# A change to a kernel

A Trainium2 kernel in raw Bass. Each change is traced through the code before it is run; then its result is given, and at the end why.

## The inputs

From the reference program:

~~~python
D_MODEL = 1024
BATCH = 1
SEQ = 1024
DEPTH = 1
HEAD_DIM = 64
D_MIX = D_MODEL
N_HEADS_A = 8
N_HEADS_B = 8
WIDTH_A = N_HEADS_A * HEAD_DIM
WIDTH_B = N_HEADS_B * HEAD_DIM
ROT_DIM = HEAD_DIM // 4
ROPE_THETA = 500000.0
DILATED_PATTERNS = ((128, 1), (512, 4), (2048, 16))
WIN_BLOCK = 128
KV_LATENT = 128
IDX_HEADS = 4
IDX_DIM = 64
TOPK_MAX = 256
Q_BLOCK = 128
EPS = 1e-6
IN_SPLITS = (WIDTH_A, WIDTH_A, WIDTH_A, WIDTH_A,
             WIDTH_B, KV_LATENT, WIDTH_B,
             IDX_HEADS * IDX_DIM, IDX_DIM, IDX_HEADS)
D_IN = sum(IN_SPLITS)
kernel_name = "hybrid_dilated_window_dsa_parallel_heads"
_drawn_inputs = setup_inputs
def setup_inputs(seed: int = 0) -> dict:
    key = jax.random.key(seed)
    ks = jax.random.split(key, 12)
    x = jax.random.normal(ks[0], (BATCH, SEQ, D_MODEL), jnp.float32)
    start = jax.random.randint(ks[1], (BATCH, 1), 0, 4096, dtype=jnp.int32)
    positions = (start + jnp.arange(SEQ, dtype=jnp.int32)[None, :]).astype(jnp.int32)
    def gain(k, n):
        return 1.0 + 0.01 * jax.random.normal(k, (DEPTH, n), jnp.float32)
    return {
        "x": x,
        "positions": positions,
        "norm_in_gain": gain(ks[2], D_MODEL),
        "w_in": jax.random.normal(ks[3], (DEPTH, D_MODEL, D_IN), jnp.float32) * D_MODEL ** -0.5,
        "kv_norm_gain": gain(ks[4], KV_LATENT),
        "w_uk": jax.random.normal(ks[5], (DEPTH, KV_LATENT, HEAD_DIM), jnp.float32) * KV_LATENT ** -0.5,
        "w_uv": jax.random.normal(ks[6], (DEPTH, N_HEADS_B, KV_LATENT, HEAD_DIM), jnp.float32) * KV_LATENT ** -0.5,
        "idx_k_norm_gain": gain(ks[7], IDX_DIM),
        "branch_norm_gain_a": gain(ks[8], WIDTH_A),
        "branch_norm_gain_b": gain(ks[9], WIDTH_B),
        "w_out": jax.random.normal(ks[10], (DEPTH, D_MIX, D_MODEL), jnp.float32) * D_MIX ** -0.5,
        "final_norm_gain": 1.0 + 0.01 * jax.random.normal(ks[11], (D_MODEL,), jnp.float32),
    }
def setup_inputs(seed=0):
    import zlib
    import numpy as np
    out = dict(_drawn_inputs(seed))
    spreads = {}
    factors = {'kv_norm_gain': 19.118,
     'branch_norm_gain_a': 64.0,
     'branch_norm_gain_b': 64.0,
     'final_norm_gain': 31.992}
    for name, (base, spread) in spreads.items():
        noise = np.random.default_rng([zlib.crc32(name.encode()), seed]).standard_normal(out[name].shape)
        drawn = base * np.exp(spread * noise) if base else spread * noise
        out[name] = __import__('jax').numpy.asarray(drawn.astype(out[name].dtype))
    for name, factor in factors.items():
        out[name] = (out[name] * factor).astype(out[name].dtype)
    return out
~~~

## The kernel

This version passes the check below. Parts that the changes do not touch are left out, as marked.

~~~python
import math
import numpy as np
import concourse.bass as bass
from concourse import mybir
from contextlib import ExitStack
F32 = mybir.dt.float32
F32R = mybir.dt.float32r
BF16 = mybir.dt.bfloat16
I32 = mybir.dt.int32
U8 = mybir.dt.uint8
ALU = mybir.AluOpType
ACT = mybir.ActivationFunctionType
P = 128
SEQ = 1024
D = 1024
HD = 64
HA = HB = 8
WIDTH = HA * HD
# ... lines 19 to 22 left out
EPS = 1e-6
# ... lines 24 to 30 left out
T = SEQ // P
KT = D // P
# ... lines 33 to 35 left out
IDXW = IH * HD + HD + IH + LAT
CH_IDX, CH_QA, CH_KA, CH_VA, CH_QB, CH_ZA, CH_ZB, CH_OUT0, CH_OUT1 = range(9)
NIN = 7
CHUNK_COL = {CH_QA: QA0, CH_KA: KA0, CH_VA: VA0, CH_QB: QB0, CH_ZA: ZA0, CH_ZB: ZB0}
CHUNK_W = [IDXW] + [512] * 8
CI_IQ, CI_IK, CI_IW, CI_CKV = 0, IH * HD, IH * HD + HD, IH * HD + HD + IH
NSTAGE = 3
SPILL = 4
SEL = range(TOPK // P, T)
NSEL = len(SEL)
SOFF = {}
# ... lines 47 to 53 left out
HEADS = HA + HB
UNITS = [(head, t) for head in range(HEADS) for t in TORD]
NU = len(UNITS)
LAG_T, LAG_V = 3, 4
SM_SLOTS, PT_SLOTS = 4, 3
# ... lines 59 to 61 left out
def side_uses(i):
    if i >= NU:
        return []
    head, j = divmod(i, T)
    names = []
    if head == 0 and j < 2:
        names.append(("kbt", j))
    if head + 1 < HEADS and 2 <= j < 2 + len(prep_names(head + 1)):
# ... lines 70 to 75 stand in the diff
    for _h in range(IH):
        _at = (CH_QA * 4 + 1) * KT + 6 + (IH * _i + _h) // 3
        _names = IDX_STEPS.setdefault((_at // (4 * KT), _at // KT % 4, _at % KT), [])
# ... lines 79 to 83 left out
def transpose_uses():
    uses = [(("rows",), "V")]
# ... lines 86 to 90 left out
    uses += [(n, "V") for n in prep_names(0)]
    for i in range(NU + LAG_T):
        uses += [(n, "A" if n[0] == "vb" else "V") for n in side_uses(i)]
# ... lines 94 to 107 stand in the diff
        banks.append(bank)
        before.append(last.get(bank))
        last[bank] = n
    return banks, before
USE_BANK, USE_BEFORE = bank_ring()
def freed(n):
    return sum(e == "A" for _, e in USES[:n + 1]), sum(e == "V" for _, e in USES[:n + 1])
def rounded(n):
    return sum(e == "V" and name[0] not in ("p", "rows") for name, e in USES[:n + 1])
def hybrid_layer(nc, x, positions, norm_in_gain, w_in, kv_norm_gain, w_uk, w_uv, idx_k_norm_gain,
# ... lines 118 to 121 left out
    K = 1024
    def at(name, shape, dt, offset):
        size = int(np.prod(shape[1:])) * mybir.dt.size(dt)
        assert base + offset + size <= limit, (name, base + offset + size, limit)
        return nc.alloc_sbuf_tensor_at(name, shape, dt, offset=base + offset)
    cursor = [0]
    def sb(name, shape, dt=F32):
        o = cursor[0]
        cursor[0] += (int(np.prod(shape[1:])) * mybir.dt.size(dt) + 31) // 32 * 32
        return at(name, shape, dt, o)
    def sem(name):
        return ctx.enter_context(nc.semaphore(name))
    with ctx:
# ... lines 135 to 144 left out
        ms = sb("ms", [P, T])
        rs = sb("rs", [P, T])
        ms_i = sb("ms_i", [P, 2 * T])
# ... lines 148 to 154 stand in the diff
        denom = sb("denom", [P, HEADS, T])
        rden = sb("rden", [P, HEADS, T])
        cnt = sb("cnt", [P, NSEL])
# ... lines 158 to 160 left out
        acc = sb("acc", [P, NSEL], I32)
        mag = sb("mag", [P, NSEL], I32)
        cand = sb("cand", [P, NSEL], I32)
# ... lines 164 to 169 stand in the diff
        whi = at("whi", [P, KT, 512], F32R, o)
        wlo = at("wlo", [P, KT, 512], F32R, o + 16 * K)
        wraw = at("wraw", [P, NSTAGE, 512], F32, o + 32 * K)
        R = o + (32 + 2 * NSTAGE) * K
        uhi = at("uhi", [P, KT, SEQ], F32R, R)
        ulo = at("ulo", [P, KT, SEQ], F32R, R + 32 * K)
# ... lines 176 to 182 left out
        kb = at("kb", [P, T, 2, HD], F32, R + 60 * K)
        Q = R + 64 * K
        xraw = at("xraw", [P, T, D], F32, Q)
# ... lines 186 to 192 stand in the diff
        xsq = at("xsq", [P, 2, D], BF16, S + 17 * K)
        dist = at("dist", [P, SEQ], I32, S)
        resid = at("resid", [P, SEQ], I32, S + 4 * K)
# ... lines 196 to 210 stand in the diff
        posf = at("posf", [T, P], F32, W + 512)
        ang = at("ang", [P, T, HALF], F32, W + K)
        ang2 = at("ang2", [P, T, HALF], F32, W + K + 256)
        turns = at("turns", [P, T, HALF], F32, W + K + 512)
        turni = at("turni", [P, T, HALF], I32, W + K + 768)
# ... lines 216 to 234 stand in the diff
        s_rows = sem("gain_and_positions_in")
        s_small = sem("small_in")
        s_wf = [sem(f"w_first{k}_in") for k in range(KT)]
        s_w = [sem(f"w_in{n}") for n in range(NSTAGE)]
        s_wg = sem("w_times_gain")
        s_whi = sem("w_rounded")
        s_wsplit = sem("w_split")
# ... lines 242 to 246 left out
        s_tr = sem("transposed")
        s_hi = sem("rounded_part")
        s_fa = sem("freed_by_act")
        s_fv = sem("freed_by_dve")
        s_proj = sem("projected")
# ... lines 252 to 272 left out
        s_sc = sem("scores")
        s_mk = sem("masked")
        s_ex = sem("exps")
# ... lines 276 to 289 stand in the diff
        s_hr = sem("h_rstd")
        s_res = sem("result")
        s_out = sem("stored")
        block = ctx.enter_context(nc.Block())
        def w_landing(n):
            c, k = divmod(n, KT)
            if c == 0:
                return wfirst[k // (KT // 2)][:, k % (KT // 2), 0:IDXW], s_wf[k], 32
            m = n - KT
            return wraw[:, m % NSTAGE, :], s_w[m % NSTAGE], 16 * (m // NSTAGE + 1)
        def tbank(name, lanes=slice(0, P)):
            return psum[lanes, USE_BANK[USE_AT[name]], :]
        def mask_of(head, t):
            n = (t + 1) * P
            if head < HA:
                return strip[:, SEQ - n:SEQ]
# ... lines 306 to 311 stand in the diff
        def _(sp):
            def load_w(g):
                c, k = divmod(g, KT)
                if g >= KT + NSTAGE:
                    sp.wait_ge(s_wsplit, g - NSTAGE + 1)
                dst, sw, _ = w_landing(g)
                rows = slice(k * P, (k + 1) * P)
                if c == CH_IDX:
                    sp.dma_start(dst[:, 0:CI_CKV], w_in[0, rows, IQ0:D_IN]).then_inc(sw, 16)
                    sp.dma_start(dst[:, CI_CKV:IDXW], w_in[0, rows, CKV0:CKV0 + LAT]).then_inc(sw, 16)
                elif c < NIN:
                    sp.dma_start(dst, w_in[0, rows, CHUNK_COL[c]:CHUNK_COL[c] + 512]).then_inc(sw, 16)
# ... lines 324 to 329 stand in the diff
            sp.wait_ge(s_x[T - 3], 16)
            sp.dma_start(g_kv[:, :], kv_norm_gain.to_broadcast([P, LAT])).then_inc(s_small, 16)
            sp.dma_start(g_ik[:, :], idx_k_norm_gain.to_broadcast([P, HD])).then_inc(s_small, 16)
            sp.dma_start(uk[:, :], w_uk[0]).then_inc(s_small, 16)
            sp.dma_start(uv[:, :, :], w_uv[0].rearrange("h c d -> c h d")).then_inc(s_small, 16)
            def store_spill(c, t):
                n = (c - CH_QB) * T + t
                if c == CH_QB:
                    sp.wait_ge(s_rope, 2 * T + t + 1)
                    dst = q_dram
                else:
                    sp.wait_ge(s_pev, c * T + t + 1)
                    dst = z_dram[c - CH_ZA]
                sp.dma_start(dst[t], spill[:, n % SPILL, :]).then_inc(s_spill[n % SPILL], 16)
# ... lines 344 to 350 left out
                for t in range(6, T if c >= CH_QB else 0):
                    store_spill(c, t)
            for n in range(SPILL):
# ... lines 354 to 385 stand in the diff
            inv = np.float32(THETA) ** (-np.arange(0, ROT, 2, dtype=np.float32) / np.float32(ROT))
            g.memset(ident[:, :], 0.0).then_inc(s_const, 1)
            g.memset(neg_half[:, :], -0.5).then_inc(s_const, 1)
# ... lines 389 to 399 left out
                            base=TOPK - P, pattern=[[-1, TOPK]], channel_multiplier=1).then_inc(s_const, 1)
            g.iota(dist[:, :], pattern=[[-1, SEQ]], base=(T - 1) * P, channel_multiplier=1).then_inc(s_const, 1)
# ... lines 402 to 409 stand in the diff
            def rstd(dst, src):
                return g.tensor_tensor(dst, src, neg_half[:, 0:src.shape[1]], ALU.pow)
            steps = [0]
            def rope(v, t, heads, done):
# ... lines 414 to 416 left out
                g.tensor_tensor(ropeA[:, 0:heads, :], v[:, :, 0:ROT], c, ALU.mult).then_inc(s_ropei, 1)
                g.tensor_tensor(ropeB[:, 0:heads, :], v[:, :, 0:ROT], s, ALU.mult).then_inc(s_ropei, 1)
                pool.wait_ge(s_ropei, steps[0] + 2)
                g.tensor_tensor(v[:, :, 0:HALF], ropeA[:, 0:heads, 0:HALF], ropeB[:, 0:heads, HALF:ROT],
                                ALU.subtract).then_inc(s_ropei, 1)
                g.tensor_tensor(v[:, :, HALF:ROT], ropeA[:, 0:heads, HALF:ROT], ropeB[:, 0:heads, 0:HALF],
                                ALU.add).then_inc(done[0], 1)
# ... lines 424 to 469 left out
            pool.wait_ge(s_fa, freed(USE_AT[("kb",)])[0])
            for t in range(T):
                rope(kb[:, t, :, :], t, 2, roped_kb)
                if t < 2:
# ... lines 474 to 486 stand in the diff
            def w_high(n):
# ... lines 488 to 505 stand in the diff
            def bank_copy(name, dst):
                act.wait_ge(s_tr, USE_AT[name] + 1)
                a.activation(dst, tbank(name)[:, 0:dst.free_size()], ACT.Copy).then_inc(s_fa, 1)
            def squares(t):
# ... lines 510 to 520 left out
            act.wait_ge(s_fv, freed(USE_AT[("rows",)])[1])
# ... lines 522 to 583 left out
            def side(name):
                kind, head = name[0], name[1]
                if kind == "vb":
                    bank_copy(name, vb[:, head, :])
                    return
# ... lines 589 to 598 stand in the diff
            for name in prep_names(0):
                side(name)
            for i in range(NU + LAG_T):
                for name in side_uses(i):
                    side(name)
                if i >= LAG_T:
                    u = i - LAG_T
                    for n, (b, nb) in enumerate(PT_PARTS[u]):
                        if USES[USE_AT[("p", u, n)]][1] == "A":
                            if u >= PT_SLOTS:
                                act.wait_ge(s_pv, u - PT_SLOTS + 1)
                            bank_copy(("p", u, n), pt[:, u % PT_SLOTS, b * P:(b + nb) * P])
                if i < NU:
                    head, t = UNITS[i]
                    act.wait_ge(s_mk, i + 1)
# ... lines 614 to 640 stand in the diff
            te = nc.tensor
            def bank_free(name):
                before = USE_BEFORE[USE_AT[name]]
                if before is not None:
# ... lines 645 to 647 left out
                    if by_dve:
                        pe.wait_ge(s_fv, by_dve)
            def turn(name, tiles):
                bank_free(name)
                b = tbank(name)
                for j, v in enumerate(tiles):
                    ins = te.matmul(b[0:v.shape[1], j * P:(j + 1) * P], v, ident[:, :], start=True, stop=True,
                                    is_transpose=True)
                ins.then_inc(s_tr, 1)
            def both(v):
                return v.rearrange("p a d -> p (a d)")
            def x_turn(t):
                pe.wait_ge(s_x[t], 16)
                for gg in range(2):
# ... lines 662 to 671 stand in the diff
                        pe.wait_ge(s_wsplit, c * KT + k + 1)
                    for t in (2 * p, 2 * p + 1):
                        dst, cols = proj_bank(c, t), slice(t * P, (t + 1) * P)
                        if k == 0:
                            src_ready(t)
                        te.matmul(dst, uhi[:, k, cols], whi[:, k, 0:w], start=(k == 0), stop=False)
                        te.matmul(dst, uhi[:, k, cols], wlo[:, k, 0:w], start=False, stop=False)
                        ins = te.matmul(dst, ulo[:, k, cols], whi[:, k, 0:w], start=False, stop=(k == KT - 1))
                        if k == KT - 1:
                            ins.then_inc(s_proj, 1)
                        elif p == 3 and t == T - 1:
                            ins.then_inc(s_wused, 1)
                    if c == 0 and (p, k) in X_STEPS:
                        x_turn(X_STEPS[p, k])
                    for name in IDX_STEPS.get((c, p, k), ()):
                        idx_step(name)
            def idx_step(name):
# ... lines 689 to 697 left out
                else:
# ... lines 699 to 701 left out
                    if k0 == 0 and h == 0:
                        pe.wait_ge(s_fv, freed(USE_AT[("iq", t)])[1])
                    if n >= 2:
                        pe.wait_ge(s_rel, n - 1)
                    dst, q = psum[:, 2 + n % 2, 0:w], iqst[:, t % 2, h * P:(h + 1) * P]
                    te.matmul(dst, q, ikhi[:, k0:k0 + w], start=True, stop=False)
# ... lines 708 to 714 stand in the diff
            x_turn(0)
            x_turn(1)
            for c in range(NIN):
                for p in range(4):
                    pair(c, p, lambda t: pe.wait_ge(s_fv, freed(USE_AT[("x", t, 1)])[1]) if c == 0 else None)
            def side(name):
                kind, head = name[0], name[1]
                if kind == "vb":
# ... lines 723 to 728 stand in the diff
                else:
                    if head == HA and kind == "q":
# ... lines 731 to 736 left out
                    cols = slice(head % HA * HD, (head % HA + 1) * HD)
                    turn(name, [src[:, 4 * name[2] + j, cols] for j in range(4)])
            def scores(i):
# ... lines 740 to 743 left out
                if i % T == 0:
                    pe.wait_ge(s_fv, freed(USE_AT[prep_names(head)[-1]])[1])
# ... lines 746 to 748 left out
                for k0 in range(0, n, 512):
                    w = min(512, n - k0)
                    dst = psum[:, 2 + 2 * (i % 2) + k0 // 512, 0:w]
# ... lines 752 to 760 left out
            def values(u):
# ... lines 762 to 768 left out
                cols = slice(head % HA * HD, (head % HA + 1) * HD)
                dst = psum[:, OBANK[head % 2], t * HD:(t + 1) * HD]
                for b in range(t + 1):
                    ins = te.matmul(dst, pt[:, u % PT_SLOTS, b * P:(b + 1) * P], v[:, b, cols],
                                    start=(b == 0), stop=(b == t))
                ins.then_inc(s_pv, 1)
            pe.wait_ge(s_pev, NIN * T)
            pe.wait_ge(s_rel, IH * len(IDX_GROUPS))
            bank_free(("kb",))
            for t in range(T):
                ins = te.matmul(tbank(("kb",))[:, t * HD:(t + 1) * HD], ckvT[:, t * P:(t + 1) * P], uk[:, :],
                                start=True, stop=True)
            ins.then_inc(s_tr, 1)
# ... lines 782 to 784 left out
            for i in range(NU + LAG_V):
                for name in side_uses(i):
                    side(name)
                if i < NU:
                    scores(i)
                if LAG_T <= i < NU + LAG_T:
# ... lines 791 to 811 stand in the diff
            n_steps = [0]
            def step(ins):
                n_steps[0] += 1
                ins.then_inc(s_v, 1)
                dve.wait_ge(s_v, n_steps[0])
# ... lines 817 to 835 stand in the diff
                dve.wait_ge(s_const, 3 + HALF)
                step(v.tensor_tensor(ang[:, :, :], post[:, :].unsqueeze(2).to_broadcast([P, T, HALF]),
                                     freq[:, :].unsqueeze(1).to_broadcast([P, T, HALF]), ALU.mult))
# ... lines 839 to 864 left out
            def strip_end():
                step(v.scalar_tensor_tensor(mult[:, :], dist[:, :], 0.0, mult[:, :], ALU.is_ge, ALU.mult))
                step(v.tensor_scalar(strip[:, :], mult[:, :], 0.0, -BIG, ALU.is_equal, ALU.mult))
                for m in range(2, len(PATTERNS) + 1):
# ... lines 869 to 883 stand in the diff
                    strip_pattern(p)
            for n, (t0, t1) in enumerate(IDX_TILES):
# ... lines 886 to 888 left out
                for t in range(t0, t1):
                    dve.wait_ge(s_pev, t + 1)
                    for j, (c0, c1) in enumerate(((CI_CKV, IDXW), (CI_IK, CI_IW))):
                        col = proji[:, t, c0:c1]
                        step(v.tensor_tensor_reduce(out=junk[:, 0:c1 - c0], in0=col, in1=col, scale=1.0,
                                                    scalar=0.0, op0=ALU.mult, op1=ALU.add,
                                                    accum_out=ms_i[:, j * T + t:j * T + t + 1]))
# ... lines 896 to 898 left out
                v.tensor_scalar(m, m, 1.0 / HD, EPS, ALU.mult, ALU.add).then_inc(s_mi, 1)
# ... lines 900 to 963 left out
            def tie_step(n):
                j, part = divmod(n, 5)
                w, s = (SEL[j] + 1) * P, score[:, rows(SEL[j])]
                if n == 0:
                    dve.wait_ge(s_wsplit, (NIN + 1) * KT)
# ... lines 969 to 972 left out
                elif part == 2:
                    step(v.scalar_tensor_tensor(eq[:, 0:w], rank[:, 0:w], need[:, j:j + 1], eq[:, 0:w],
                                                ALU.is_le, ALU.mult))
                elif part == 3:
# ... lines 977 to 982 stand in the diff
                    return
# ... lines 984 to 989 stand in the diff
                    q = qst[:, head % 2, cols]
                    part_low(name, q[HD:P], q[0:HD], slice(0, HD))
                else:
                    part_low(name, klo[:, head % 2, cols], khi[:, head % 2, cols])
            def mask(i):
# ... lines 995 to 997 left out
                if i >= SM_SLOTS:
                    dve.wait_ge(s_tr, USE_AT[("p", i - SM_SLOTS, len(PT_PARTS[i - SM_SLOTS]) - 1)] + 1)
                b = 2 + 2 * (i % 2)
                src = psum[:, b:b + 2, :].rearrange("p a b -> p (a b)")[:, 0:n]
                v.tensor_tensor_reduce(out=sm[:, i % SM_SLOTS, 0:n], in0=src, in1=mask_of(head, t), scale=-SCALE,
                                       scalar=3e38, op0=ALU.add, op1=ALU.min,
                                       accum_out=shift[:, i:i + 1]).then_inc(s_mk, 1)
            def normalise(head):
                dve.wait_ge(s_pv, T * (head + 1))
                dve.wait_ge(s_ex, T * (head + 1))
                v.reciprocal(rden[:, head, :], denom[:, head, :]).then_inc(s_rd, 1)
                dve.wait_ge(s_rd, head + 1)
                dst = (qa if head < HA else qb)[:, :, head % HA * HD:(head % HA + 1) * HD]
# ... lines 1011 to 1016 stand in the diff
                for name in side_uses(i):
                    side(name)
# ... lines 1019 to 1022 left out
                if i >= LAG_T:
                    u = i - LAG_T
                    for n, (b, nb) in enumerate(PT_PARTS[u]):
                        name = ("p", u, n)
                        if USES[USE_AT[name]][1] == "V":
                            dve.wait_ge(s_tr, USE_AT[name] + 1)
                            if u >= PT_SLOTS:
                                dve.wait_ge(s_pv, u - PT_SLOTS + 1)
                            v.tensor_copy(pt[:, u % PT_SLOTS, b * P:(b + nb) * P], tbank(name)[:, 0:nb * P])\
                                .then_inc(s_fv, 1)
# ... lines 1033 to 1094 stand in the diff
    import numpy as _np
    import concourse.bacc as _bacc
    from concourse import mybir as _mybir
# ... lines 1098 to 1100 left out
    for name in _INS:
        a = _np.ascontiguousarray(inputs[name])
        arrays[f"in_{name}"] = a
        args.append(nc.dram_tensor(f"in_{name}", a.shape, _mybir.dt.from_np(a.dtype), kind="ExternalInput").ap())
    args.append(nc.dram_tensor("out", (1, SEQ, D), F32, kind="ExternalOutput").ap())
# ... lines 1106 to 1108 left out
~~~

## The check

Each version is built for the chip and then run in the instruction-level simulator with its race detector on. The run must end, and the outputs must be finite and agree with the reference within bounds. A version can fail by a data race, a semaphore race, a deadlock, NaN or inf, wrong values, a read of memory that it has not written, or a refusal by the build. The simulator fills memory that was never written with NaN and refuses most reads of bytes that still belong to an earlier tile.

## Change 1, to the kernel above

~~~diff
--- before.py
+++ after.py
@@ -70,6 +70,8 @@
         names.append(prep_names(head + 1)[j - 2])
     if head < HA and j == 6:
         names.append(("vb", head))
+    if head >= HA and j == 6:
+        names.append(("ya", head - HA))
     return names
 IDX_STEPS = {(CH_QA, 1, 3): [("ckv", 0), ("ik", 0), ("ckv", 1), ("ik", 1), ("iq", SEL[0])]}
 for _i, (_t, _k0, _w) in enumerate(IDX_GROUPS):
@@ -94,14 +96,13 @@
         if i >= LAG_T:
             u = i - LAG_T
             uses += [(("p", u, n), "A" if part == (0, 4) else "V") for n, part in enumerate(PT_PARTS[u])]
-    for t in range(T):
-        uses += [(("y", t, g), "V") for g in range(2)]
+    uses += [(("yb", t), "V") for t in range(T)]
     return uses
 USES = transpose_uses()
 USE_AT = {name: n for n, (name, _) in enumerate(USES)}
 def bank_ring():
     banks, before, last = [], [], {}
-    first, end = USE_AT[("kb",)], USE_AT[("y", 0, 0)]
+    first, end = USE_AT[("kb",)], USE_AT[("yb", 0)]
     for n in range(len(USES)):
         ring = (1, 6, 5) if first <= n < end else (1, 6)
         bank = ring[(n - first) % len(ring)]
@@ -148,7 +149,7 @@
         rs_i = sb("rs_i", [P, 2 * T])
         ms_y = sb("ms_y", [P, 2 * T])
         rs_y = sb("rs_y", [P, 2 * T])
-        ms_o = sb("ms_o", [P, T])
+        ms_o = sb("ms_o", [P, 2 * T])
         rs_o = sb("rs_o", [P, T])
         iw = sb("iw", [P, T, IH])
         shift = sb("shift", [P, NU])
@@ -164,6 +165,7 @@
         bit = sb("bit", [P, 2], I32)
         need = sb("need", [P, NSEL])
         ginT = sb("ginT", [P, KT])
+        gyT = sb("gyT", [P, KT])
         ropeA = sb("ropeA", [P, HA, ROT])
         ropeB = sb("ropeB", [P, HA, ROT])
         o = (cursor[0] + 63) // 64 * 64
@@ -186,7 +188,6 @@
         qa = at("qa", [P, T, WIDTH], F32, Q)
         ka = at("ka", [P, T, WIDTH], F32, Q + 16 * K)
         qb = at("qb", [P, T, WIDTH], F32, Q + 16 * K)
-        sq = at("sq", [P, 2, D], F32, Q)
         S = Q + 32 * K
         score = at("score", [P, STOT], F32, S)
         ckvT = at("ckvT", [P, SEQ], F32, S + 17 * K)
@@ -196,15 +197,14 @@
         ikdup = at("ikdup", [P, T, 2, HD], F32, S)
         hit = at("hit", [P, SEQ], F32, S + 8 * K)
         mult = at("mult", [P, SEQ], F32, S + 12 * K)
-        hres = at("hres", [P, T, D], F32, S)
+        hres = [at("hres0", [P, T, 512], F32, S), at("hres1", [P, T, 512], F32, Q)]
+        fgain = at("fgain", [P, D], F32, S + 17 * K)
         V = S + 21 * K
         proji = at("proji", [P, T, IDXW], F32, V)
         va = at("va", [P, T, WIDTH], F32, V)
         ikhi = at("ikhi", [P, SEQ], F32R, V + 16 * K)
         iklo = at("iklo", [P, SEQ], F32R, V + 20 * K)
         pt = at("pt", [P, PT_SLOTS, SEQ], F32, V + 16 * K)
-        fgain = at("fgain", [P, D], F32, V + 16 * K)
-        gy = at("gy", [P, D], F32, V + 20 * K)
         W = V + 24 * K
         iqst = at("iqst", [P, 2, IH * P], F32R, W)
         posr = at("posr", [T, P], I32, W)
@@ -216,19 +216,27 @@
         post = at("post", [P, T], F32, W + 2 * K)
         freq = at("freq", [P, HALF], F32, W + 2 * K + 64)
         junk = at("junk", [P, P], F32, W + 3 * K)
+        gyr = at("gyr", [KT, P], F32, W + 2 * K + 640)
         ginr = at("ginr", [KT, P], F32, W + 2 * K + 128)
         eq = at("eq", [P, SEQ], BF16, W + 4352 + 8 * K)
         rank = at("rank", [P, SEQ], F32, o + 32 * K)
         hits = at("hits", [P, STOT], U8, W)
         relu = at("relu", [P, 4, 512], F32, W + 4352)
         spill = at("spill", [P, SPILL, 512], F32, W + 4352)
-        zin = at("zin", [P, 2, 2, 512], F32, W + 4352)
+        za_in = at("za_in", [P, 2, 512], F32, W + 4352)
+        zb_in = at("zb_in", [P, 2, T, HD], F32, W + 4352 + 4 * K)
+        ysq = at("ysq", [P, 2, 512], BF16, W + 4352 + 8 * K)
+        yhi = [at("yhi_a", [P, KT // 2, SEQ], F32R, V), at("yhi_b", [P, KT // 2, SEQ], F32R, R + 32 * K)]
+        ylo = [at("ylo_a", [P, KT // 2, SEQ], F32R, R + 16 * K), at("ylo_b", [P, KT // 2, SEQ], F32R, R + 48 * K)]
+        whi1 = at("whi1", [P, KT, 512], F32R, R)
+        wlo1 = at("wlo1", [P, KT, 512], F32R, V + 16 * K)
         kdup = at("kdup", [P, 2, T, 2, HD], F32, W + 4352)
         wfirst = [at("wfirst0", [P, KT // 2, 512], F32, V + 16 * K),
                   at("wfirst1", [P, KT // 2, 512], F32, W + 4352)]
         psum = ctx.enter_context(nc.psum_tensor("psum", [P, 8, 512], F32))
         PROJ_BANKS = ((0, 7), (4, 5))
         OBANK = (0, 7)
+        OUT_BANKS = ((4, 5), (2, 3), (0, 7))
         q_dram = nc.dram_tensor("qb_spill", [T, P, WIDTH], F32, kind="Internal").ap()
         z_dram = [nc.dram_tensor(f"z{b}_spill", [T, P, WIDTH], F32, kind="Internal").ap() for b in range(2)]
         s_x = [sem(f"x_in{t}") for t in range(T)]
@@ -276,14 +284,16 @@
         s_pv = sem("pv")
         s_rd = sem("rden_done")
         s_on = sem("o_normed")
-        s_z = [sem(f"z_in{n}") for n in range(2)]
-        s_y = sem("gated")
+        s_za = [sem(f"za_in{n}") for n in range(2)]
+        s_zb = [sem(f"zb_in{n}") for n in range(2)]
+        s_ya = sem("a_gated")
+        s_yb = sem("b_gated")
         s_yss = sem("y_squares")
         s_ym = sem("y_means")
         s_yr = sem("y_rstd")
-        s_ys = sem("y_scaled")
-        s_xr = [sem(f"residual_in{n}") for n in range(4)]
-        s_gend = sem("end_gains_in")
+        s_xr = [[sem(f"residual{c}_in{n}") for n in range(T // 2)] for c in range(2)]
+        s_gend = sem("final_gain_in")
+        s_h0 = sem("branch_a_added")
         s_h = sem("residual_added")
         s_hs = sem("h_squares")
         s_hm = sem("h_means")
@@ -306,6 +316,8 @@
             if t in SOFF:
                 return score[:, SOFF[t]:SOFF[t] + n]
             return causal[:, TOPK - n:TOPK]
+        def w_split(c):
+            return (whi1, wlo1) if c == CH_OUT1 else (whi, wlo)
         def proj_bank(c, t):
             return psum[:, PROJ_BANKS[((c * T + t) // 2) % 2][t % 2], 0:CHUNK_W[c]]
         @block.sync
@@ -324,6 +336,9 @@
                 else:
                     sp.dma_start(dst, w_out[0, rows, (c - NIN) * 512:(c - NIN + 1) * 512]).then_inc(sw, 16)
             sp.dma_start(ginr[:, :], norm_in_gain.rearrange("o (t p) -> (o t) p", p=P)).then_inc(s_rows, 16)
+            for b, gain in enumerate((branch_norm_gain_a, branch_norm_gain_b)):
+                sp.dma_start(gyr[b * KT // 2:(b + 1) * KT // 2, :],
+                             gain.rearrange("o (t p) -> (o t) p", p=P)).then_inc(s_rows, 16)
             sp.dma_start(posr[:, :], positions.rearrange("o (t p) -> (o t) p", p=P)).then_inc(s_rows, 16)
             for k in range(KT):
                 load_w(k)
@@ -354,32 +369,39 @@
                 sp.wait_ge(s_spill[n], 16 * 3 * T // SPILL)
             sp.wait_ge(s_tr, USE_AT[("k", HA - 1, 1)] + 1)
             sp.dma_start(qb[:, :, :], q_dram.rearrange("t p n -> p t n")).then_inc(s_qb, 16)
-            def load_z(t):
+            def load_za(t):
                 if t >= 2:
-                    sp.wait_ge(s_yss, 2 * (t - 1))
-                for b in range(2):
-                    sp.dma_start(zin[:, t % 2, b, :], z_dram[b][t]).then_inc(s_z[t % 2], 16)
-            sp.wait_ge(s_tr, USE_AT[("k", HA - 1, 1)] + 1)
-            load_z(0)
-            load_z(1)
+                    sp.wait_ge(s_ya, t - 1)
+                sp.dma_start(za_in[:, t % 2, :], z_dram[0][t]).then_inc(s_za[t % 2], 16)
+            def load_zb(m):
+                if m >= 2:
+                    sp.wait_ge(s_yb, m - 1)
+                sp.dma_start(zb_in[:, m % 2, :, :], z_dram[1][:, :, m * HD:(m + 1) * HD]
+                             .rearrange("t p d -> p t d")).then_inc(s_zb[m % 2], 16)
+            for m in range(HB):
+                load_za(m)
+                load_zb(m)
+            for k in range(NSTAGE):
+                load_w(CH_OUT1 * KT + k)
+            xt = x[0].rearrange("(t p) n -> p t n", p=P)
+            def load_residual(c, n):
+                sp.dma_start(hres[c][:, 2 * n:2 * n + 2, :], xt[:, 2 * n:2 * n + 2, c * 512:(c + 1) * 512])\
+                    .then_inc(s_xr[c][n], 16)
+            sp.dma_start(fgain[:, :], final_norm_gain.unsqueeze(0).to_broadcast([P, D])).then_inc(s_gend, 16)
+            sp.wait_ge(s_tr, USE_AT[("ya", T - 1)] + 1)
+            for n in range(T // 2):
+                load_residual(1, n)
             sp.wait_ge(s_mk, NU)
-            sp.wait_ge(s_pv, NU)
-            sp.dma_start(gy[:, 0:WIDTH], branch_norm_gain_a.to_broadcast([P, WIDTH])).then_inc(s_gend, 16)
-            sp.dma_start(gy[:, WIDTH:D], branch_norm_gain_b.to_broadcast([P, WIDTH])).then_inc(s_gend, 16)
-            sp.dma_start(fgain[:, :], final_norm_gain.unsqueeze(0).to_broadcast([P, D])).then_inc(s_gend, 16)
-            xt = x[0].rearrange("(t p) n -> p t n", p=P)
-            for t in range(2, T):
-                load_z(t)
-                if t % 2:
-                    n = t // 2 - 1
-                    sp.dma_start(hres[:, 2 * n:2 * n + 2, :], xt[:, 2 * n:2 * n + 2, :]).then_inc(s_xr[n], 16)
-            sp.dma_start(hres[:, 6:8, :], xt[:, 6:8, :]).then_inc(s_xr[3], 16)
-            for k in range(KT):
+            for n in range(T // 2):
+                load_residual(0, n)
+            for k in range(NSTAGE, KT):
                 load_w(CH_OUT1 * KT + k)
             for t in range(T):
-                sp.wait_ge(s_res, t + 1)
-                sp.dma_start(out[0, t * P:(t + 1) * P, :], hres[:, t, :]).then_inc(s_out, 16)
-            sp.wait_ge(s_out, 16 * T)
+                sp.wait_ge(s_res, 2 * t + 2)
+                for c in range(2):
+                    sp.dma_start(out[0, t * P:(t + 1) * P, c * 512:(c + 1) * 512], hres[c][:, t, :])\
+                        .then_inc(s_out, 16)
+            sp.wait_ge(s_out, 32 * T)
         @block.gpsimd
         def _(pool):
             g = nc.gpsimd
@@ -402,8 +424,8 @@
             def w_low(n):
                 c, k = divmod(n, KT)
                 pool.wait_ge(s_whi, n + 1)
-                raw, hi = w_landing(n)[0], whi[:, k, 0:CHUNK_W[c]].bitcast(F32)
-                g.tensor_tensor(wlo[:, k, 0:CHUNK_W[c]], raw, hi, ALU.subtract).then_inc(s_wsplit, 1)
+                raw, hi = w_landing(n)[0], w_split(c)[0][:, k, 0:CHUNK_W[c]].bitcast(F32)
+                g.tensor_tensor(w_split(c)[1][:, k, 0:CHUNK_W[c]], raw, hi, ALU.subtract).then_inc(s_wsplit, 1)
             def lows(c):
                 for k in range(KT):
                     w_low(c * KT + k)
@@ -474,13 +496,23 @@
                     double(t)
             for head in range(2, HA):
                 double(head)
+            pool.wait_ge(s_on, HA)
             for t in range(T):
-                pool.wait_ge(s_ym, t + 1)
-                rstd(rs_y[:, 2 * t:2 * t + 2], ms_y[:, 2 * t:2 * t + 2]).then_inc(s_yr, 1)
-            lows(CH_OUT1)
+                pool.wait_ge(s_za[t % 2], 16 * (t // 2 + 1))
+                g.tensor_tensor(qa[:, t, :], qa[:, t, :], za_in[:, t % 2, :], ALU.mult).then_inc(s_ya, 1)
+            def y_rstd(n, cols, squares):
+                pool.wait_ge(s_yss, squares)
+                m = ms_y[:, cols]
+                g.tensor_scalar(m, m, 1.0 / WIDTH, EPS, ALU.mult, ALU.add).then_inc(s_ym, 1)
+                pool.wait_ge(s_ym, n + 1)
+                rstd(rs_y[:, cols], m).then_inc(s_yr, 1)
+            y_rstd(0, slice(0, T), T)
+            for t in range(T):
+                y_rstd(t + 1, slice(T + t, T + t + 1), T + t + 1)
+                w_low(CH_OUT1 * KT + t)
             for t in range(T):
                 pool.wait_ge(s_hm, t + 1)
-                rstd(rs_o[:, t:t + 1], ms_o[:, t:t + 1]).then_inc(s_hr, 1)
+                rstd(rs_o[:, t:t + 1], ms_o[:, T + t:T + t + 1]).then_inc(s_hr, 1)
         @block.scalar
         def _(act):
             a = nc.scalar
@@ -488,18 +520,17 @@
                 c, k = divmod(n, KT)
                 raw, landed, count = w_landing(n)
                 act.wait_ge(landed, count)
-                if c < NIN:
-                    a.activation(raw, raw, ACT.Copy, scale=ginT[:, k:k + 1]).then_inc(s_wg, 1)
-                    act.wait_ge(s_wg, n + 1)
-                if c:
+                gain = (ginT if c < NIN else gyT)[:, k:k + 1]
+                a.activation(raw, raw, ACT.Copy, scale=gain).then_inc(s_wg, 1)
+                act.wait_ge(s_wg, n + 1)
+                if c == CH_OUT1:
+                    act.wait_ge(s_pv, NU)
+                elif c:
                     if k < KT - 1:
                         act.wait_ge(s_wused, (c - 1) * (KT - 1) + k + 1)
                     else:
                         act.wait_ge(s_proj, c * T)
-                a.activation(whi[:, k, 0:CHUNK_W[c]], raw, ACT.Copy).then_inc(s_whi, 1)
-            def highs(c):
-                for k in range(KT):
-                    w_high(c * KT + k)
+                a.activation(w_split(c)[0][:, k, 0:CHUNK_W[c]], raw, ACT.Copy).then_inc(s_whi, 1)
             def part_high(name, dst):
                 act.wait_ge(s_tr, USE_AT[name] + 1)
                 a.activation(dst, tbank(name, slice(0, dst.shape[0])), ACT.Copy).then_inc(s_hi, 1)
@@ -589,10 +620,21 @@
                 if kind == "kbt":
                     part_high(name, kbhi[:, head * 512:(head + 1) * 512])
                     return
+                if kind == "ya":
+                    part_high(name, yhi[0][:, :, head * P:(head + 1) * P])
+                    return
                 cols = slice(name[2] * 512, (name[2] + 1) * 512)
                 if head >= 2:
                     act.wait_ge(s_sc, T * (head - 1))
                 part_high(name, qst[0:HD, head % 2, cols] if kind == "q" else khi[:, head % 2, cols])
+            def y_squares(b, t):
+                n = b * T + t
+                if b == 0:
+                    act.wait_ge(s_ya, t + 1)
+                if n >= 2:
+                    act.wait_ge(s_yss, n - 1)
+                a.activation(ysq[:, n % 2, :], (qa if b == 0 else qb)[:, t, :], ACT.Square,
+                             accum_out=ms_y[:, n:n + 1]).then_inc(s_yss, 1)
             act.wait_ge(s_tr, USE_AT[("kb",)] + 1)
             src = tbank(("kb",)).rearrange("p (t d) -> p t d", d=HD).unsqueeze(2).to_broadcast([P, T, 2, HD])
             a.activation(kb[:, :, :, :], src, ACT.Copy).then_inc(s_fa, 1)
@@ -614,27 +656,24 @@
                     v = sm[:, i % SM_SLOTS, 0:(t + 1) * P]
                     a.activation(v, v, ACT.Exp, bias=shift[:, i:i + 1], scale=-1.0,
                                  accum_out=denom[:, head, t:t + 1]).then_inc(s_ex, 1)
-            def y_squares(t):
-                for b in range(2):
-                    act.wait_ge(s_y, 2 * t + b + 1)
-                    y = (qa if b == 0 else qb)[:, t, :]
-                    a.activation(zin[:, t % 2, b, :], y, ACT.Square,
-                                 accum_out=ms_y[:, 2 * t + b:2 * t + b + 1]).then_inc(s_yss, 1)
-            def y_high(t):
-                for gg in range(2):
-                    part_high(("y", t, gg), uhi[:, 4 * gg:4 * gg + 4, t * P:(t + 1) * P])
+                    if head >= HA and i % T == T - 1:
+                        y_squares(0, head - HA)
+            def yb_high(t):
+                part_high(("yb", t), yhi[1][:, :, t * P:(t + 1) * P])
+            yb_high(0)
+            yb_high(1)
+            act.wait_ge(s_yb, HB)
             for t in range(T):
-                y_squares(t)
-                if t >= 3:
-                    y_high(t - 3)
-            for t in range(T - 3, T):
-                y_high(t)
-            highs(CH_OUT1)
-            for t in range(T):
-                act.wait_ge(s_h, T + t + 1)
                 if t >= 2:
-                    act.wait_ge(s_hs, t - 1)
-                a.activation(sq[:, t % 2, :], hres[:, t, :], ACT.Square, accum_out=ms_o[:, t:t + 1])\
+                    yb_high(t)
+                y_squares(1, t)
+                w_high(CH_OUT1 * KT + t)
+            for n in range(2 * T):
+                c, t = divmod(n, T)
+                act.wait_ge(s_h, n + 1)
+                if n >= 2:
+                    act.wait_ge(s_hs, n - 1)
+                a.activation(ysq[:, n % 2, :], hres[c][:, t, :], ACT.Square, accum_out=ms_o[:, n:n + 1])\
                     .then_inc(s_hs, 1)
         @block.tensor
         def _(pe):
@@ -662,10 +701,8 @@
                     turn(("x", t, gg), [xraw[:, t, (4 * gg + j) * P:(4 * gg + j + 1) * P] for j in range(4)])
             def pair(c, p, src_ready):
                 q = c * 4 + p
-                if 2 <= q < NIN * 4:
+                if q >= 2:
                     pe.wait_ge(s_pev, 2 * (q - 1))
-                if q >= NIN * 4 + 2:
-                    pe.wait_ge(s_h, 2 * (q - NIN * 4 - 1))
                 w = CHUNK_W[c]
                 for k in range(KT):
                     if p == 0:
@@ -708,7 +745,7 @@
                     te.matmul(dst, q, iklo[:, k0:k0 + w], start=False, stop=True).then_inc(s_isc, 1)
             pe.wait_ge(s_const, 3 + HALF + 3 + 1)
             pe.wait_ge(s_posf, 1)
-            for n, v in enumerate((ginr, posf)):
+            for n, v in enumerate((ginr, posf, gyr)):
                 ins = te.matmul(tbank(("rows",))[:, n * T:(n + 1) * T], v[:, :], ident[0:T, 0:T], start=True,
                                 stop=True, is_transpose=True)
             ins.then_inc(s_tr, 1)
@@ -723,6 +760,9 @@
                     bank_free(name)
                     te.matmul(tbank(name), ckvT[:, head * P:(head + 1) * P],
                               uv[:, :, :].rearrange("p h d -> p (h d)"), start=True, stop=True).then_inc(s_tr, 1)
+                elif kind == "ya":
+                    pe.wait_ge(s_ya, head + 1)
+                    turn(name, [qa[:, head, j * P:(j + 1) * P] for j in range(4)])
                 elif kind == "kbt":
                     pe.wait_ge(s_kbr, 4 * (head + 1))
                     turn(name, [both(kb[:, 4 * head + j]) for j in range(4)])
@@ -791,21 +831,46 @@
                     p_turn(i - LAG_T)
                 if i >= LAG_V:
                     values(i - LAG_V)
-            def y_turn(t):
-                pe.wait_ge(s_ys, 2 * t + 2)
-                for gg in range(2):
-                    y = qa if gg == 0 else qb
-                    turn(("y", t, gg), [y[:, t, j * P:(j + 1) * P] for j in range(4)])
-            for t in range(4):
-                y_turn(t)
-            for c in (CH_OUT0, CH_OUT1):
-                for p in range(4):
-                    if c == CH_OUT0 and p in (1, 2):
-                        y_turn(2 * p + 2)
-                        y_turn(2 * p + 3)
-                    if c == CH_OUT0 and p < 2:
-                        pe.wait_ge(s_on, HEADS)
-                    pair(c, p, lambda t: pe.wait_ge(s_fv, freed(USE_AT[("y", t, 1)])[1]) if c == CH_OUT0 else None)
+            def yb_turn(t):
+                if t == 0:
+                    pe.wait_ge(s_yb, HB)
+                turn(("yb", t), [qb[:, t, j * P:(j + 1) * P] for j in range(4)])
+            def out_part(n, b):
+                c, t = CH_OUT0 + n // T, n % T
+                hi, lo = w_split(c)
+                if b == 0 and n == 0:
+                    pe.wait_ge(s_fv, freed(USE_AT[("ya", T - 1)])[1])
+                if b == 0 and n == 2:
+                    pe.wait_ge(s_on, HEADS)
+                if b == 0 and n >= 3:
+                    pe.wait_ge(s_h, n - 2)
+                if b == 1 and c == CH_OUT0:
+                    pe.wait_ge(s_fv, freed(USE_AT[("yb", t)])[1])
+                dst, cols = psum[:, OUT_BANKS[n % 3][b], :], slice(t * P, (t + 1) * P)
+                for j in range(KT // 2):
+                    k = b * KT // 2 + j
+                    if t == 0:
+                        pe.wait_ge(s_wsplit, c * KT + k + 1)
+                    te.matmul(dst, yhi[b][:, j, cols], hi[:, k, :], start=(j == 0), stop=False)
+                    te.matmul(dst, yhi[b][:, j, cols], lo[:, k, :], start=False, stop=False)
+                    ins = te.matmul(dst, ylo[b][:, j, cols], hi[:, k, :], start=False, stop=(j == KT // 2 - 1))
+                if b == 1:
+                    ins.then_inc(s_proj, 1)
+            out_part(0, 0)
+            out_part(1, 0)
+            yb_turn(0)
+            yb_turn(1)
+            out_part(2, 0)
+            out_part(0, 1)
+            yb_turn(2)
+            out_part(1, 1)
+            yb_turn(3)
+            for n in range(2, 2 * T):
+                if n + 1 < 2 * T:
+                    out_part(n + 1, 0)
+                out_part(n, 1)
+                if n + 2 < T:
+                    yb_turn(n + 2)
         @block.vector
         def _(dve):
             v = nc.vector
@@ -817,19 +882,20 @@
             def part_low(name, dst, hi, lanes=slice(0, P)):
                 dve.wait_ge(s_hi, rounded(USE_AT[name]))
                 v.tensor_tensor(dst, tbank(name, lanes), hi.bitcast(F32), ALU.subtract).then_inc(s_fv, 1)
-            dve.wait_ge(s_rows, 32)
+            dve.wait_ge(s_rows, 64)
             v.tensor_copy(posf[:, :], posr[:, :]).then_inc(s_posf, 1)
             dve.wait_ge(s_tr, USE_AT[("rows",)] + 1)
             v.tensor_copy(ginT[:, :], tbank(("rows",))[:, 0:T])
+            v.tensor_copy(gyT[:, :], tbank(("rows",))[:, 2 * T:3 * T])
             v.tensor_copy(post[:, :], tbank(("rows",))[:, T:2 * T]).then_inc(s_fv, 1)
             def x_mean(t):
                 dve.wait_ge(s_ss, t + 1)
                 v.tensor_scalar(ms[:, t:t + 1], ms[:, t:t + 1], 1.0 / D, EPS, ALU.mult, ALU.add)\
                     .then_inc(s_mean, 1)
-            def u_low(kind, t):
+            def u_low(t):
                 for gg in range(2):
                     cols = slice(t * P, (t + 1) * P)
-                    part_low((kind, t, gg), ulo[:, 4 * gg:4 * gg + 4, cols], uhi[:, 4 * gg:4 * gg + 4, cols])
+                    part_low(("x", t, gg), ulo[:, 4 * gg:4 * gg + 4, cols], uhi[:, 4 * gg:4 * gg + 4, cols])
             def angles():
                 flat = [P, T * HALF]
                 dve.wait_ge(s_fv, freed(USE_AT[("rows",)])[1])
@@ -869,15 +935,15 @@
                     step(v.tensor_scalar(hit[:, :], mult[:, :], float(m), math.log(m) / SCALE,
                                          ALU.is_equal, ALU.mult))
                     step(v.tensor_tensor(strip[:, :], strip[:, :], hit[:, :], ALU.add))
-            u_low("x", 0)
-            u_low("x", 1)
+            u_low(0)
+            u_low(1)
             angles()
             x_mean(0)
             x_mean(1)
             dve.wait_ge(s_const, 3 + HALF + 3 + 3)
             for p in range(T // 2 - 1):
-                u_low("x", 2 * p + 2)
-                u_low("x", 2 * p + 3)
+                u_low(2 * p + 2)
+                u_low(2 * p + 3)
                 x_mean(2 * p + 2)
                 x_mean(2 * p + 3)
                 if p < 2:
@@ -977,6 +1043,9 @@
                     step(v.scalar_tensor_tensor(s, s, candf(j), eq[:, 0:w], ALU.is_gt, ALU.add))
                 else:
                     step(v.tensor_scalar(s, s, BIG, -BIG, ALU.mult, ALU.add))
+            def y_low(name, b, t):
+                cols = slice(t * P, (t + 1) * P)
+                part_low(name, ylo[b][:, :, cols], yhi[b][:, :, cols])
             def side(name):
                 kind, head = name[0], name[1]
                 if kind == "vb":
@@ -984,6 +1053,9 @@
                 if kind == "kbt":
                     cols = slice(head * 512, (head + 1) * 512)
                     part_low(name, kblo[:, cols], kbhi[:, cols])
+                    return
+                if kind == "ya":
+                    y_low(name, 0, head)
                     return
                 cols = slice(name[2] * 512, (name[2] + 1) * 512)
                 if kind == "q":
@@ -1011,6 +1083,11 @@
                 src = psum[:, OBANK[head % 2], :].rearrange("p (t d) -> p t d", d=HD)
                 v.tensor_tensor(dst, src, rden[:, head, :].unsqueeze(2).to_broadcast([P, T, HD]), ALU.mult)\
                     .then_inc(s_on, 1)
+                if head >= HA:
+                    m = head - HA
+                    dve.wait_ge(s_on, head + 1)
+                    dve.wait_ge(s_zb[m % 2], 16 * (m // 2 + 1))
+                    v.tensor_tensor(dst, dst, zb_in[:, m % 2, :, :], ALU.mult).then_inc(s_yb, 1)
             for name in prep_names(0):
                 side(name)
             for i in range(NU + LAG_T):
@@ -1033,62 +1110,36 @@
                 if i >= T + LAG_V and (i - LAG_V) % T == 0:
                     normalise((i - LAG_V) // T - 1)
             normalise(HEADS - 1)
-            def y_of(b, t):
-                return (qa if b == 0 else qb)[:, t, :]
-            def gate(t):
-                dve.wait_ge(s_z[t % 2], 32 * (t // 2 + 1))
-                if t == 0:
-                    dve.wait_ge(s_on, HEADS)
-                for b in range(2):
-                    v.tensor_tensor(y_of(b, t), y_of(b, t), zin[:, t % 2, b, :], ALU.mult).then_inc(s_y, 1)
-            def y_mean(t):
-                dve.wait_ge(s_yss, 2 * t + 2)
-                v.tensor_scalar(ms_y[:, 2 * t:2 * t + 2], ms_y[:, 2 * t:2 * t + 2], 1.0 / WIDTH, EPS,
-                                ALU.mult, ALU.add).then_inc(s_ym, 1)
-            def y_scale(t):
-                dve.wait_ge(s_yr, t + 1)
-                if t == 0:
-                    dve.wait_ge(s_gend, 48)
-                for b in range(2):
-                    v.scalar_tensor_tensor(y_of(b, t), y_of(b, t), rs_y[:, 2 * t + b:2 * t + b + 1],
-                                           gy[:, b * WIDTH:(b + 1) * WIDTH], ALU.mult, ALU.mult).then_inc(s_ys, 1)
-            for t in range(T + 2):
-                if t < T:
-                    gate(t)
-                if 1 <= t <= T:
-                    y_mean(t - 1)
-                if t >= 2:
-                    y_scale(t - 2)
-                if 3 <= t < 7:
-                    u_low("y", t - 3)
-            def residual(c, t):
-                half = c - CH_OUT0
-                dve.wait_ge(s_proj, c * T + t + 1)
-                if half == 0 and t % 2 == 0:
-                    dve.wait_ge(s_xr[t // 2], 16)
-                d = hres[:, t, half * 512:(half + 1) * 512]
-                v.tensor_tensor(d, proj_bank(c, t), d, ALU.add).then_inc(s_h, 1)
-            for p in range(4):
-                residual(CH_OUT0, 2 * p)
-                residual(CH_OUT0, 2 * p + 1)
-                if p < 2:
-                    u_low("y", 2 * p + 4)
-                    u_low("y", 2 * p + 5)
-            def h_mean(t):
-                dve.wait_ge(s_hs, t + 1)
-                v.tensor_scalar(ms_o[:, t:t + 1], ms_o[:, t:t + 1], 1.0 / D, EPS, ALU.mult, ALU.add)\
-                    .then_inc(s_hm, 1)
-            def result(t):
+            def residual(n):
+                c, t = divmod(n, T)
+                dve.wait_ge(s_proj, NIN * T + n + 1)
+                if t % 2 == 0:
+                    dve.wait_ge(s_xr[c][t // 2], 16)
+                if c == 0:
+                    dve.wait_ge(s_yr, t + 2)
+                d = hres[c][:, t, :]
+                part_a, part_b = (psum[:, bank, :] for bank in OUT_BANKS[n % 3])
+                v.scalar_tensor_tensor(d, part_a, rs_y[:, t:t + 1], d, ALU.mult, ALU.add).then_inc(s_h0, 1)
+                dve.wait_ge(s_h0, n + 1)
+                v.scalar_tensor_tensor(d, part_b, rs_y[:, T + t:T + t + 1], d, ALU.mult, ALU.add).then_inc(s_h, 1)
+            y_low(("yb", 0), 1, 0)
+            y_low(("yb", 1), 1, 1)
+            for t in range(T):
+                residual(t)
+                if t + 2 < T:
+                    y_low(("yb", t + 2), 1, t + 2)
+            dve.wait_ge(s_hs, T)
+            step(v.tensor_scalar(ms_o[:, 0:T], ms_o[:, 0:T], 1.0 / D, EPS, ALU.mult, ALU.add))
+            dve.wait_ge(s_gend, 16)
+            for t in range(T):
+                residual(T + t)
+                dve.wait_ge(s_hs, T + t + 1)
+                m = ms_o[:, T + t:T + t + 1]
+                v.scalar_tensor_tensor(m, m, 1.0 / D, ms_o[:, t:t + 1], ALU.mult, ALU.add).then_inc(s_hm, 1)
                 dve.wait_ge(s_hr, t + 1)
-                v.scalar_tensor_tensor(hres[:, t, :], hres[:, t, :], rs_o[:, t:t + 1], fgain[:, :],
-                                       ALU.mult, ALU.mult).then_inc(s_res, 1)
-            for p in range(4):
-                residual(CH_OUT1, 2 * p)
-                residual(CH_OUT1, 2 * p + 1)
-                for t in (2 * p, 2 * p + 1):
-                    h_mean(t)
-                for t in (2 * p, 2 * p + 1):
-                    result(t)
+                for c in range(2):
+                    v.scalar_tensor_tensor(hres[c][:, t, :], hres[c][:, t, :], rs_o[:, t:t + 1],
+                                           fgain[:, c * 512:(c + 1) * 512], ALU.mult, ALU.mult).then_inc(s_res, 1)
 _INS = ["x", "positions", "norm_in_gain", "w_in", "kv_norm_gain", "w_uk", "w_uv", "idx_k_norm_gain",
         "branch_norm_gain_a", "branch_norm_gain_b", "w_out", "final_norm_gain"]
 def kernel(**inputs):
~~~

### Trace

1. The diff, in order.
   - Uses list: `("ya", head - HA)` added at j == 6 of each B head; the `y` uses become `("yb", t)`. Bank ring ends at `("yb", 0)`.
   - Small tensors: `ms_o` widened to 2T, `gyT` added.
   - SBUF map: `sq`, `gy` and `zin` go. `hres` is split into S and Q, and `fgain` moves to S+17K. New are `gyr`, `za_in`, `zb_in`, `ysq`, `yhi`, `ylo`, `whi1`, `wlo1` and `OUT_BANKS`.
   - Semaphores: `s_za`, `s_zb`, `s_ya`, `s_yb`, `s_h0`, and a two-level `s_xr`; `s_y` and `s_ys` removed.
   - SP: `gyr` loads, interleaved z loads, early CH_OUT1 loads, residual loads per half, per-half stores.
   - Pool: gates branch A, then y means and rstd, then OUT1 low parts.
   - ACT: branch gains folded into `w_out`, `y_squares(0, .)` inside attention, `yb` high parts, squares of h per half.
   - PE: third `rows` transpose, `ya` turns, `out_part`.
   - DVE: `gyT` copy, `y_low`, gating of B in `normalise`, two-part residual, results.

2. Gains. `s_rows` now collects 4 DMAs, 64, and DVE waits for 64. `gyr` occupies W+2688 to W+3200 on 8 partitions, after `ginr`, which ends at W+2688. `junk` starts at W+3072, so it overlaps. Does a `junk` write hit unread `gyr`? `junk` is written by DVE only after its wait on the `rows` turn, which is the last reader of `gyr`. PE reads `gyr` after `s_posf`, which follows `s_rows` 64. The `gyT` copy sits in front of the copy that increments `s_fv`, on a FIFO engine, and ACT waits on that count. Closed.

3. Transposes and banks. The `rows` turn writes columns 0:8, 8:16 and 16:24 of one bank, and DVE copies 2T:3T = 16:24. `ya(m)` sits at i = 64+8m+6: i = 70 for m=0, 126 for m=7. All three engines that handle it walk `side_uses(i)` in the same order. It is tagged "V", so `rounded` counts it, and ACT rounds it once through `part_high`.

4. Gating of branch A. Pool waits `s_on` 8. DVE runs `normalise(7)` at i = 68, before i = 70 needs `s_ya` 1. Can SP starve it? `load_za(t)` sits behind `load_zb(t-1)`, which waits `s_yb` t-2. For t=7 that is 5, from `normalise(12)` at i = 108, while `ya(7)` is needed at i = 126. For t=2 no blocking count precedes it beyond `s_ya` 1. No cycle appears. `za_in` and `zb_in` cover `kdup`, and SP has already waited for `("k", HA-1, 1)`. Each slot's reload waits for its earlier reader.

5. `yhi_a` covers V to V+16K, where `va` lies. The last reader is values(63), issued on PE at i = 67. PE turns `ya(0)` at i = 70, and ACT writes after its `s_tr`; matmuls complete in program order. Closed. `ylo_a` covers R+16K to R+32K; the attention operands there are declared in left-out lines, so no finding rests on it.

6. `ysq` covers `eq` at W+4352+8K. `y_squares(0, 0)` follows the exp of i = 71, which waited `s_mk` 72. DVE had then masked every B tile of head 8, so the tie steps that feed those masks are done. Its slot reuse waits `s_yss` n-1. Closed.

7. Moved residual buffer: `hres1` is at Q, `[P, T, 512]` F32, the same bytes as `qa`. `hres1[:, 6:8, :]` is exactly `qa[:, 6:8, :]`.
   SP does `sp.wait_ge(s_tr, USE_AT[("ya", T - 1)] + 1)` and then `load_residual(1, n)` for n = 0..3.
   Who still reads `qa` then? PE's turn is finished, which is what the wait says. ACT also reads it: `if head >= HA and i % T == T - 1: y_squares(0, head - HA)`, an ACTIVATE Square over `qa[:, t, :]`.
   - First trip: t=0 at i=71, long before.
   - Middle trip, t=6 at i=119: PE issues the `ya(7)` turn at i = 126, after `p_turn(122)`, which needs the exps of unit 122. ACT is a strict FIFO, so the squares of tile 6 precede those exps. Ordered.
   - Last trip, t=7: the square follows the exp of i = 127 in ACT's stream. The `ya(7)` turn is in PE's side work of i = 126, before `scores(126)` and `scores(127)` are even issued. So the turn's increment of `s_tr` comes before the exp of 127 and cannot imply that the square has read `qa[:, 7, :]`.

8. Does another SP wait supply the edge? In front of the load stand `load_zb(7)` (`s_yb` 6), the three OUT1 weight loads (`s_wsplit` 62 to 64, from OUT0) and `fgain` with no wait. `s_mk` NU comes only after these four loads, and `s_yss` is waited on by ACT and Pool, not SP. `load_residual(1, 3)` therefore writes bytes of tile 7 with nothing ordering it after the ACT read. ACT's increment from that read reaches SP only later. This is an unordered read and DMA write of SBUF. If the DMA wins, `ms_y` column 7 sums squares of x instead.

9. Remaining waits in brief. `hres0` over `score` waits for `s_mk` 128. `fgain` over `ckvT` follows all `vb` and `kb` readers. `whi1` waits `s_pv` 128, and `wlo1` follows it through `s_whi`; it ends at W+8192, below `zb_in` at W+8448. Its overlap with `za_in` follows Pool's own multiplies through the `s_ya` and later waits.

10. Output banks. `out_part(0, 0)` uses bank 4 and `out_part(1, 0)` bank 2 after values(127), so the scores there were masked. `out_part(2, 0)` uses bank 0 after `s_on` 16. For n ≥ 3, `s_h` n-2 means unit n-3 has left both of its banks. Each group starts with start=True in its own bank. Closed.

11. Tail. Mean of h: columns 0:8 become sum/D+EPS, then the second half is added with 1/D, and Pool's rstd waits `s_hm`. Stores wait `s_res` 2t+2, and the final count is 32·8. `y_rstd` numbering gives residual(t) its `s_yr` t+2. These hold.

12. Weighing: the space, count and bank checks close. The one open pair is `load_residual(1, 3)` against `y_squares(0, 7)` on `qa[:, 7, :]`. The missing edge is there on every schedule, whether or not the timing also spoils values, so a race report is the expected first failure.

Verdict before the run: it fails with a data race (chance of passing: 7 in 100).

### Result

The version failed with a data race.

~~~text
RaceCondition: Single-core race (core 0)
READ(qa_98) without proper synchronization with prior op WRITE(hres1_110) that updates residual1_in3 to 16, but this READ only waited on residual1_in3 >= 0. The prior op is SDMA packets on HWDGE queue of SP (qSPDynamicHW) engines 0,1,2,3,4,5,6,7,8,9,10,11,12,13,14,15 (#128 on engine 0).
Prior Instruction I-376 :  SP DMACopy out=[dt.float32@hres1_110_set+3072:[[4096, 128], [512, 2], [1, 512]]] in=[dt.float32@in_x_set+786944:[[1024, 128], [131072, 2], [1, 512]]] queue=qSPDynamicHW mode=Copy oob_is_err=True cce_op=AluOpType.bypass single_packet=False ant_dge_precooked=True  update:S[residual1_in3]+=16
Current Instruction I-2377 : ACT Activation wait:S[y_squares]>=6 out=[dt.bfloat16@ysq_136_set+512:[[1024, 128], [1, 512]], dt.float32@ms_y_63_set+7:[[16, 128], [1, 1]]] in=[dt.float32@qa_98_set+3584:[[4096, 128], [1, 512]], 0, 1, 0] func=ActivationFunctionType.Square  update:S[y_squares]++1
~~~

## Trying a fix

Steps 7 and 8 found it: I-2377 is `y_squares(0, 7)` (`y_squares>=6`, `ms_y` column 7) reading `qa[:, 7, :]`, and I-376 is `load_residual(1, 3)`, raising `residual1_in3`. SP needs the squares' own count, `s_yss`, before each pair's load.

~~~diff
--- before.py
+++ after.py
@@ -391,4 +391,5 @@
             sp.wait_ge(s_tr, USE_AT[("ya", T - 1)] + 1)
             for n in range(T // 2):
+                sp.wait_ge(s_yss, 2 * n + 2)
                 load_residual(1, n)
             sp.wait_ge(s_mk, NU)
~~~

Load n overwrites tiles 2n and 2n+1, whose squares are increments 2n+1 and 2n+2 of `s_yss`, so n = 3 waits for 8. The squares need only `s_ya`, fed by loads that SP issued earlier, so no cycle arises. Later increments follow the counted ones in ACT's order. The risk is the output phase, which had hardly run: `whi1`, `wlo1` and `ylo_b` lie over operands declared partly in left-out lines. Chance of passing: 84 in 100.

The patched version passed the check.

The run confirms that waiting on `s_yss` removes the race and that the output phase passes; it was not run on a chip. The patch cures the fault. "before each pair's load" is too wide: only n = 3 lacked the order, and the waits for n = 0 to 2 ask for squares already ordered. "The squares need only `s_ya`" is false: `y_squares(0, 7)` also waits for `s_yss` 6 and follows the exp of unit 127, which waits for `s_mk` 128. None of these closes a cycle.

## Why change 1 failed

The Trainium skill's page "Trainium Architecture — The Big Picture" gives the rule: engines run in parallel and synchronize only through semaphores. Here the wait on PE's `ya(7)` turn says nothing of ACT's square of tile 7, because that square follows the exp of unit 127, and PE issues the turn before `scores(127)`. Before the change no DMA wrote over the gated `qa`: `hres` lay at `S`, and `sq`, at `Q`, was written by ACT itself. On a chip the load could land first, and the sum would then take x instead of the gated values (not run); the hazard is real there.

The trace in hindsight. Steps 7 and 8 decided it, and they hold. The bounds in step 9 hold: `wlo1` starts at V+16K, is 16 KiB long and W is V+24K, so it ends at W+8192, and `zb_in` starts above it, at W+4352+4096 = W+8448. Step 5 left `ylo_a` open, because its neighbours are declared on lines left out. The run of the patched version reports no race there, nor in what the space, bank and count checks covered.

To carry over. When a DMA destination is moved onto a buffer that engines use, list every reader and writer and check that the DMA's waits cover, directly or through a chain of waits, the last access of each, here ACT's square as well as PE's transpose.
